# Expert weight streaming: load granularity, landing semaphores and the split's waits

A Trainium2 kernel in raw Bass, reviewed for correctness before it was run.

## The reference

~~~python
import jax, jax.numpy as jnp
from jax import lax
import numpy as np
D_MODEL = 1024
BATCH = 1
SEQ = 128
DEPTH = 2
DEC_BATCH = 1
DEC_SEQ = 256
PAST_LEN = 128
GRID_W = 64
N_MIX = (DEPTH + 1) // 2
N_CONV = DEPTH // 2
MLA_HEADS = 8
MLA_NOPE = 64
MLA_ROPE = 32
MLA_V = 64
Q_LORA = 384
KV_LORA = 256
ROPE_BASE = 10000.0
Q_BLOCK = 128
RET_HEADS = 8
RET_DK = 64
RET_DV = 64
RET_CHUNK = 128
EVEN_SPLITS = (Q_LORA, KV_LORA, MLA_ROPE, RET_HEADS * RET_DK, RET_HEADS * RET_DK,
               RET_HEADS * RET_DV, RET_HEADS * RET_DV)
IN_EVEN = sum(EVEN_SPLITS)
MIX_WIDTH = MLA_HEADS * MLA_V + RET_HEADS * RET_DV
CONV_W = 3
D_FF = 2816
N_EXPERTS = 8
TOP_K = 2
D_FF_EXPERT = 2816
ALPHA = (2.0 * DEPTH) ** 0.25
BETA = (8.0 * DEPTH) ** -0.25
kernel_name = 'hybrid_mla_retention_shortconv_diffusion_step'
def _layer_norm(x, g, b, eps=1e-5):
    xf = x.astype(jnp.float32)
    mu = jnp.mean(xf, -1, keepdims=True)
    var = jnp.mean(jnp.square(xf - mu), -1, keepdims=True)
    y = (xf - mu) * lax.rsqrt(var + eps)
    return (y * g.astype(jnp.float32) + b.astype(jnp.float32)).astype(x.dtype)
def _rms_norm(x, g, eps=1e-6):
    xf = x.astype(jnp.float32)
    y = xf * lax.rsqrt(jnp.mean(jnp.square(xf), -1, keepdims=True) + eps)
    return (y * g.astype(jnp.float32)).astype(x.dtype)
def _head_norm(x, eps=1e-5):
    xf = x.astype(jnp.float32)
    mu = jnp.mean(xf, -1, keepdims=True)
    var = jnp.mean(jnp.square(xf - mu), -1, keepdims=True)
    return (xf - mu) * lax.rsqrt(var + eps)
def _rope(x, cos, sin):
    xf = x.astype(jnp.float32)
    x1, x2 = xf[..., 0::2], xf[..., 1::2]
    out = jnp.stack([x1 * cos - x2 * sin, x1 * sin + x2 * cos], axis=-1)
    return out.reshape(x.shape).astype(x.dtype)
def _axial_angles(n_tok):
    rows = n_tok // GRID_W
    r, col = jnp.meshgrid(jnp.arange(rows, dtype=jnp.float32), jnp.arange(GRID_W, dtype=jnp.float32),
                          indexing='ij')
    r = r.reshape(-1)
    col = col.reshape(-1)
    n_freq = MLA_ROPE // 4
    freqs = 1.0 / (ROPE_BASE ** (jnp.arange(n_freq, dtype=jnp.float32) / n_freq))
    ang = jnp.concatenate([r[:, None] * freqs, col[:, None] * freqs], axis=-1)
    return jnp.cos(ang), jnp.sin(ang)
def _ret_angles(n_tok):
    theta = 1.0 / (10000.0 ** jnp.linspace(0.0, 1.0, RET_DK // 2, dtype=jnp.float32))
    ang = jnp.arange(n_tok, dtype=jnp.float32)[:, None] * theta
    return jnp.cos(ang), jnp.sin(ang)
def _split(x, sizes):
    idx = np.cumsum(np.array(sizes))[:-1].tolist()
    return jnp.split(x, idx, axis=-1)
def _modulation(cond, w_mod, b_mod):
    m = jax.nn.silu(cond) @ w_mod + b_mod
    return jnp.split(m[:, None, :], 6, axis=-1)
def _modulate(x, shift, scale):
    return x * (1.0 + scale) + shift
def _attention(q, k, v):
    B, Tq, H, dq = q.shape
    dv = v.shape[-1]
    nb = Tq // Q_BLOCK
    scale = dq ** -0.5
    qb = q.reshape(B, nb, Q_BLOCK, H, dq).transpose(1, 0, 2, 3, 4)
    def one_block(qblk):
        s = jnp.einsum('bqhd,bkhd->bhqk', qblk, k).astype(jnp.float32) * scale
        p = jax.nn.softmax(s, axis=-1).astype(v.dtype)
        return jnp.einsum('bhqk,bkhd->bqhd', p, v)
    out = lax.map(one_block, qb)
    return out.transpose(1, 0, 2, 3, 4).reshape(B, Tq, H, dv)
def _retention_scan(q, k, v, log_gamma, s0):
    B, T, H, _ = q.shape
    dv = v.shape[-1]
    C = RET_CHUNK
    n = T // C
    idx = jnp.arange(C, dtype=jnp.float32)
    diff = idx[:, None] - idx[None, :]
    decay_mat = jnp.where(diff >= 0, jnp.exp(jnp.maximum(diff, 0.0) * log_gamma[:, None, None]), 0.0)
    q_decay = jnp.exp((idx + 1.0) * log_gamma[:, None])
    k_decay = jnp.exp((C - 1.0 - idx) * log_gamma[:, None])
    c_decay = jnp.exp(C * log_gamma)
    def to_chunks(a):
        return a.astype(jnp.float32).reshape(B, n, C, H, a.shape[-1]).transpose(1, 0, 3, 2, 4)
    def step(S, qkv):
        qc, kc, vc = qkv
        scores = jnp.einsum('bhid,bhjd->bhij', qc, kc) * decay_mat
        inner = jnp.einsum('bhij,bhjv->bhiv', scores, vc)
        cross = jnp.einsum('bhid,bhdv->bhiv', qc, S) * q_decay[None, :, :, None]
        S = S * c_decay[None, :, None, None] + jnp.einsum('bhjd,bhjv->bhdv', kc * k_decay[None, :, :, None], vc)
        return S, inner + cross
    S_fin, out = lax.scan(step, s0.astype(jnp.float32), (to_chunks(q), to_chunks(k), to_chunks(v)))
    out = out.transpose(1, 0, 3, 2, 4).reshape(B, T, H, dv)
    return out, S_fin
def _retention(rq, rk, rv, rg, lg_f, lg_b, s0_f, s0_b):
    B, T = rq.shape[:2]
    yf, sf = _retention_scan(rq, rk, rv, lg_f, s0_f)
    yb, sb = _retention_scan(jnp.flip(rq, 1), jnp.flip(rk, 1), jnp.flip(rv, 1), lg_b, s0_b)
    y = _head_norm(yf + jnp.flip(yb, 1)).reshape(B, T, RET_HEADS * RET_DV).astype(rv.dtype)
    return y * jax.nn.silu(rg), sf.astype(rv.dtype), sb.astype(rv.dtype)
def _even_project(h, w_in, q_a_gain, kv_a_gain, w_q_b):
    B, T, _ = h.shape
    q_a, kv_a, k_pe, rq, rk, rv, rg = _split(h @ w_in, EVEN_SPLITS)
    q = (_rms_norm(q_a, q_a_gain) @ w_q_b).reshape(B, T, MLA_HEADS, MLA_NOPE + MLA_ROPE)
    ckv = _rms_norm(kv_a, kv_a_gain)
    rq = rq.reshape(B, T, RET_HEADS, RET_DK)
    rk = rk.reshape(B, T, RET_HEADS, RET_DK) * (RET_DK ** -0.5)
    rv = rv.reshape(B, T, RET_HEADS, RET_DV)
    return q, ckv, k_pe, rq, rk, rv, rg
def _mla_kv(ckv, k_pe, w_kv_b):
    B, T, _ = ckv.shape
    kv = (ckv @ w_kv_b).reshape(B, T, MLA_HEADS, MLA_NOPE + MLA_V)
    k_nope, v = kv[..., :MLA_NOPE], kv[..., MLA_NOPE:]
    k = jnp.concatenate([k_nope, jnp.broadcast_to(k_pe[:, :, None, :], (B, T, MLA_HEADS, MLA_ROPE))], axis=-1)
    return k, v
def _mix_context(h, w_in, q_a_gain, kv_a_gain, w_q_b, w_kv_b, lg_f, lg_b, w_out):
    B, L, _ = h.shape
    q, ckv, k_pe, rq, rk, rv, rg = _even_project(h, w_in, q_a_gain, kv_a_gain, w_q_b)
    k, v = _mla_kv(ckv, k_pe, w_kv_b)
    attn = _attention(q, k, v)
    zeros = jnp.zeros((B, RET_HEADS, RET_DK, RET_DV), jnp.float32)
    ret, sf, sb = _retention(rq, rk, rv, rg, lg_f, lg_b, zeros, zeros)
    y = jnp.concatenate([attn.reshape(B, L, MLA_HEADS * MLA_V), ret], axis=-1) @ w_out
    return y, ckv, k_pe, sf, sb
def _mix_latent(h, ckv_c, kpe_c, sf0, sb0, rope_cs, ret_cs, w_in, q_a_gain, kv_a_gain, w_q_b, w_kv_b,
                lg_f, lg_b, w_out):
    B, T, _ = h.shape
    q, ckv, k_pe, rq, rk, rv, rg = _even_project(h, w_in, q_a_gain, kv_a_gain, w_q_b)
    cos, sin = rope_cs
    q = jnp.concatenate([q[..., :MLA_NOPE], _rope(q[..., MLA_NOPE:], cos[:, None, :], sin[:, None, :])], axis=-1)
    k_pe = _rope(k_pe, cos, sin)
    k_l, v_l = _mla_kv(ckv, k_pe, w_kv_b)
    k_c, v_c = _mla_kv(ckv_c, kpe_c, w_kv_b)
    attn = _attention(q, jnp.concatenate([k_c, k_l], axis=1), jnp.concatenate([v_c, v_l], axis=1))
    rcos, rsin = ret_cs
    rq = _rope(rq, rcos[:, None, :], rsin[:, None, :])
    rk = _rope(rk, rcos[:, None, :], rsin[:, None, :])
    ret, _, _ = _retention(rq, rk, rv, rg, lg_f, lg_b, sf0, sb0)
    return jnp.concatenate([attn.reshape(B, T, MLA_HEADS * MLA_V), ret], axis=-1) @ w_out
def _short_conv(h, w_in, conv_w, w_out):
    b_gate, c_gate, u = jnp.split(h @ w_in, 3, axis=-1)
    z = c_gate * u
    zp = jnp.pad(z, ((0, 0), (1, 1), (0, 0)))
    y = zp[:, :-2] * conv_w[0] + zp[:, 1:-1] * conv_w[1] + zp[:, 2:] * conv_w[2]
    return (b_gate * y) @ w_out
def _swiglu(h, w_gate, w_up, w_down):
    return (jax.nn.silu(h @ w_gate) * (h @ w_up)) @ w_down
def _moe(h, router_w, router_b, exp_gate, exp_up, exp_down):
    logits = (h @ router_w).astype(jnp.float32) + router_b.astype(jnp.float32)
    top_val, top_idx = lax.top_k(logits, TOP_K)
    wts = jax.nn.softmax(top_val, axis=-1)
    combine = jnp.sum(jax.nn.one_hot(top_idx, N_EXPERTS, dtype=jnp.float32) * wts[..., None], axis=-2)
    combine = combine.astype(h.dtype)
    y = jnp.zeros_like(h)
    for e in range(N_EXPERTS):
        y = y + combine[..., e:e + 1] * _swiglu(h, exp_gate[e], exp_up[e], exp_down[e])
    return y
def setup_inputs(seed: int = 0) -> dict:
    key = jax.random.key(seed)
    ks = jax.random.split(key, 32)
    f32 = jnp.float32
    D = D_MODEL
    def nrm(i, shape, scale):
        return jax.random.normal(ks[i], shape, f32) * scale
    heads = np.arange(RET_HEADS, dtype=np.float32)
    decay_logit = jnp.asarray(np.log(2.0 ** (5.0 + heads) - 1.0), dtype=f32)
    return {
        'x_prompt': nrm(0, (BATCH, SEQ, D), 1.0),
        'x_sample': nrm(1, (DEC_BATCH, DEC_SEQ, D), 1.0),
        'c': nrm(2, (DEC_BATCH, D), 1.0),
        'cache_ckv': nrm(3, (DEC_BATCH, N_MIX, PAST_LEN, KV_LORA), 1.0),
        'cache_kpe': nrm(4, (DEC_BATCH, N_MIX, PAST_LEN, MLA_ROPE), 1.0),
        'state_ret_fwd': nrm(5, (DEC_BATCH, N_MIX, RET_HEADS, RET_DK, RET_DV), 0.5),
        'state_ret_bwd': nrm(6, (DEC_BATCH, N_MIX, RET_HEADS, RET_DK, RET_DV), 0.5),
        'c_ctx': nrm(7, (D,), 1.0),
        'w_mod': nrm(8, (DEPTH, D, 6 * D), D ** -0.5),
        'b_mod': nrm(9, (DEPTH, 6 * D), 0.02),
        'ln_g': 1.0 + nrm(10, (DEPTH, 2, D), 0.02),
        'ln_b': nrm(11, (DEPTH, 2, D), 0.02),
        'w_in_mix': nrm(12, (N_MIX, D, IN_EVEN), D ** -0.5),
        'q_a_gain': 1.0 + nrm(13, (N_MIX, Q_LORA), 0.02),
        'kv_a_gain': 1.0 + nrm(14, (N_MIX, KV_LORA), 0.02),
        'w_q_b': nrm(15, (N_MIX, Q_LORA, MLA_HEADS * (MLA_NOPE + MLA_ROPE)), Q_LORA ** -0.5),
        'w_kv_b': nrm(16, (N_MIX, KV_LORA, MLA_HEADS * (MLA_NOPE + MLA_V)), KV_LORA ** -0.5),
        'ret_decay_fwd': decay_logit[None, :] + nrm(17, (N_MIX, RET_HEADS), 0.1),
        'ret_decay_bwd': decay_logit[None, :] + nrm(18, (N_MIX, RET_HEADS), 0.1),
        'w_out_mix': nrm(19, (N_MIX, MIX_WIDTH, D), BETA * MIX_WIDTH ** -0.5),
        'w_in_conv': nrm(20, (N_CONV, D, 3 * D), D ** -0.5),
        'conv_w': nrm(21, (N_CONV, CONV_W, D), CONV_W ** -0.5),
        'w_out_conv': nrm(22, (N_CONV, D, D), BETA * D ** -0.5),
        'ffn_gate': nrm(23, (N_MIX, D, D_FF), D ** -0.5),
        'ffn_up': nrm(24, (N_MIX, D, D_FF), D ** -0.5),
        'ffn_down': nrm(25, (N_MIX, D_FF, D), BETA * D_FF ** -0.5),
        'router_w': nrm(26, (N_CONV, D, N_EXPERTS), D ** -0.5),
        'router_b': nrm(27, (N_CONV, N_EXPERTS), 0.01),
        'exp_gate': nrm(28, (N_CONV, N_EXPERTS, D, D_FF_EXPERT), D ** -0.5),
        'exp_up': nrm(29, (N_CONV, N_EXPERTS, D, D_FF_EXPERT), D ** -0.5),
        'exp_down': nrm(30, (N_CONV, N_EXPERTS, D_FF_EXPERT, D), BETA * D_FF_EXPERT ** -0.5),
    }
def reference(x_prompt, x_sample, c, cache_ckv, cache_kpe, state_ret_fwd, state_ret_bwd,
              c_ctx, w_mod, b_mod, ln_g, ln_b,
              w_in_mix, q_a_gain, kv_a_gain, w_q_b, w_kv_b, ret_decay_fwd, ret_decay_bwd, w_out_mix,
              w_in_conv, conv_w, w_out_conv,
              ffn_gate, ffn_up, ffn_down,
              router_w, router_b, exp_gate, exp_up, exp_down):
    n_lat = x_sample.shape[1]
    rope_cs = _axial_angles(n_lat)
    ret_cs = _ret_angles(n_lat)
    xp, xs = x_prompt, x_sample
    ckv_new, kpe_new, sf_new, sb_new = [], [], [], []
    for layer in range(DEPTH):
        j = layer // 2
        mp = _modulation(c_ctx[None], w_mod[layer], b_mod[layer])
        ms = _modulation(c, w_mod[layer], b_mod[layer])
        hp = _modulate(xp, mp[0], mp[1])
        hs = _modulate(xs, ms[0], ms[1])
        if layer % 2 == 0:
            lg_f = jax.nn.log_sigmoid(ret_decay_fwd[j].astype(jnp.float32))
            lg_b = jax.nn.log_sigmoid(ret_decay_bwd[j].astype(jnp.float32))
            yp, ckv, kpe, sf, sb = _mix_context(hp, w_in_mix[j], q_a_gain[j], kv_a_gain[j], w_q_b[j],
                                                w_kv_b[j], lg_f, lg_b, w_out_mix[j])
            ys = _mix_latent(hs, cache_ckv[:, j], cache_kpe[:, j], state_ret_fwd[:, j], state_ret_bwd[:, j],
                             rope_cs, ret_cs, w_in_mix[j], q_a_gain[j], kv_a_gain[j], w_q_b[j], w_kv_b[j],
                             lg_f, lg_b, w_out_mix[j])
            ckv_new.append(ckv)
            kpe_new.append(kpe)
            sf_new.append(sf)
            sb_new.append(sb)
        else:
            yp = _short_conv(hp, w_in_conv[j], conv_w[j], w_out_conv[j])
            ys = _short_conv(hs, w_in_conv[j], conv_w[j], w_out_conv[j])
        xp = _layer_norm(ALPHA * xp + mp[2] * yp, ln_g[layer, 0], ln_b[layer, 0])
        xs = _layer_norm(ALPHA * xs + ms[2] * ys, ln_g[layer, 0], ln_b[layer, 0])
        hp = _modulate(xp, mp[3], mp[4])
        hs = _modulate(xs, ms[3], ms[4])
        if layer % 2 == 0:
            fp = _swiglu(hp, ffn_gate[j], ffn_up[j], ffn_down[j])
            fs = _swiglu(hs, ffn_gate[j], ffn_up[j], ffn_down[j])
        else:
            fp = _moe(hp, router_w[j], router_b[j], exp_gate[j], exp_up[j], exp_down[j])
            fs = _moe(hs, router_w[j], router_b[j], exp_gate[j], exp_up[j], exp_down[j])
        xp = _layer_norm(ALPHA * xp + mp[5] * fp, ln_g[layer, 1], ln_b[layer, 1])
        xs = _layer_norm(ALPHA * xs + ms[5] * fs, ln_g[layer, 1], ln_b[layer, 1])
    new_ckv = jnp.stack(ckv_new, axis=1)
    new_kpe = jnp.stack(kpe_new, axis=1)
    new_ret_fwd = jnp.stack(sf_new, axis=1)
    new_ret_bwd = jnp.stack(sb_new, axis=1)
    return (xp, xs, new_ckv, new_kpe, new_ret_fwd, new_ret_bwd)
_drawn_inputs = setup_inputs
def setup_inputs(seed=0):
    import zlib
    import numpy as np
    out = dict(_drawn_inputs(seed))
    spreads = {}
    factors = {'cache_ckv': 4.302,
     'cache_kpe': 6.37,
     'state_ret_fwd': 3.557,
     'state_ret_bwd': 3.571,
     'q_a_gain': 8.0,
     'kv_a_gain': 2.914,
     'router_b': 6.16}
    for name, (base, spread) in spreads.items():
        noise = np.random.default_rng([zlib.crc32(name.encode()), seed]).standard_normal(out[name].shape)
        drawn = base * np.exp(spread * noise) if base else spread * noise
        out[name] = __import__('jax').numpy.asarray(drawn.astype(out[name].dtype))
    for name, factor in factors.items():
        out[name] = (out[name] * factor).astype(out[name].dtype)
    return out
~~~

## The kernel before

This version passed the check below.

Parts that the change does not touch are left out, as marked.

~~~python
from contextlib import ExitStack
import numpy as np
import concourse.bass as bass
from concourse import mybir
from concourse.bass import ds
F32 = mybir.dt.float32
F32R = mybir.dt.float32r
I32 = mybir.dt.int32
ALU = mybir.AluOpType
ACT = mybir.ActivationFunctionType
AX = mybir.AxisListType.X
P = 128
D = 1024
KD = D // P
TILES = 3
T_ALL = TILES * P
PAST = 128
Q_LORA, KV_LORA, ROPE, NOPE, HEADS, DV = 384, 256, 32, 64, 8, 64
HD = HEADS * DV
KQ, KKV = Q_LORA // P, KV_LORA // P
IN_EVEN = Q_LORA + KV_LORA + ROPE + 4 * HD
FF = 2816
N_EXP = 8
GRID_W = 64
ALPHA = (2.0 * 2) ** 0.25
ATT_SCALE = float(NOPE + ROPE) ** -0.5
RET_SCALE = float(DV) ** -0.5
LN_EPS, RMS_EPS = 1e-5, 1e-6
C_Q, C_KV, C_PE = 0, Q_LORA, Q_LORA + KV_LORA
C_RQ = C_PE + ROPE
C_RK, C_RV, C_RG = C_RQ + HD, C_RQ + 2 * HD, C_RQ + 3 * HD
PROJ_CHUNKS = [(0, C_RQ // 2), (C_RQ // 2, C_RQ // 2), (C_RQ, 512), (C_RK, 512), (C_RV, 512), (C_RG, 512)]
RET_CHUNKS = range(2, 6)
UNIT = 2048
RAW = 3
SPLIT = 3
AHEAD = 2
PAIR = 256
PAIRS = FF // PAIR
PHASE_PAIRS = [range(0, 6), range(6, PAIRS)]
PHASE_DOWN = [[2] * len(p) for p in PHASE_PAIRS]
WIDE = 2 * PAIR
CHUNK_PAIRS = [(0, 1), (2, 3), (4, 5), (6, 7), (8, 9), (10,)]
PHASE_CHUNKS = [range(0, 3), range(3, 6)]
CHUNKS = len(CHUNK_PAIRS)
FFN_UNITS = 3 * PAIRS
GATHER_AT = FFN_UNITS - 5
MOD_CHUNKS = [(layer, v, h) for layer in (0, 1) for v in range(6) for h in (0, 1)]
MOD_FIRST = [0, 1, 2, 3]
MOD_IN_PROJ = [6, 7]
MOD_AFTER_PROJ = [8, 9]
MOD_AFTER_MLA = [12]
MOD_IN_RET = [4, 5, 13, 14]
MOD_MID = MOD_AFTER_MLA + MOD_IN_RET
MOD_IN_FFN = {15: 10, 17: 11, 30: 15}
MOD_LN1 = 16
MOD_IN_CONV = {1: 17, 3: 18, 5: 19, 7: 20, 9: 21}
MOD_LAST = [22, 23]
MOD_ORDER = (MOD_FIRST + MOD_IN_PROJ + MOD_AFTER_PROJ + MOD_MID + list(MOD_IN_FFN.values()) + [MOD_LN1]
             + list(MOD_IN_CONV.values()) + MOD_LAST)
GATES = (4, 5, 10, 11, 16, 17)
MOD_POSTS = [sum(2 if MOD_CHUNKS[g][1] % 3 == 2 else 1 for g in MOD_ORDER[:i]) for i in range(len(MOD_ORDER) + 1)]
GATE_PLACE = [MOD_ORDER.index(g) for g in (4, 10, 16, 22)]
def _stream():
    out, at = [], {}
    def add(name, n, key=None):
        at[name if key is None else (name, key)] = len(out)
        out.extend((name, key, i) for i in range(n))
    def mods(chunks):
        for g in chunks:
            add("mod", 2, g)
    mods(MOD_FIRST)
    for c in (0, 1):
        add("proj", 1, (c, 0))
        mods(MOD_IN_PROJ[c:c + 1])
        add("proj", 1, (c, 1))
    mods(MOD_AFTER_PROJ)
    add("kv", 1), add("qb", 1), add("qa", 1)
    mods(MOD_AFTER_MLA)
    for c in RET_CHUNKS:
        for h in (0, 1):
            add("proj", 1, (c, h))
    mods(MOD_IN_RET)
    add("out0", 4)
    for u in range(FFN_UNITS):
        if u in MOD_IN_FFN:
            mods([MOD_IN_FFN[u]])
# ... lines 88 to 96 left out
STREAM, AT = _stream()
U_MOE = len(STREAM)
# ... lines 99 to 104 left out
R_COND, R_QG, R_CONVW, R_BMOD = 0, 16, 19, 43
def _constants():
# ... lines 107 to 109 left out
    parts["ident"] = np.eye(P, dtype=np.float32)
    parts["iota"] = np.broadcast_to(col, (P, P)).astype(np.float32)
    sel = np.zeros((P, 2, P), np.float32)
    sel[[0, 32], 0] = 1.0
    sel[[64, 96], 1] = 1.0
    parts["selrow"] = sel.reshape(P, -1)
    parts["selcol"] = np.ascontiguousarray(sel[:, :, 0])
    parts["decay_at"] = np.stack([i + 1, P - 1 - i, i, P - i], 1)
    parts["rank8"] = np.broadcast_to(100.0 - np.arange(8, dtype=np.float32), (P, 8)).astype(np.float32)
    parts["row8"] = np.broadcast_to(T_ALL * np.arange(8, dtype=np.float32), (P, 8)).astype(np.float32)
    parts["token"] = np.stack([i + P * n for n in range(TILES)], 1)
    parts["mhalf"] = np.full((P, 8), -0.5, np.float32)
    def tables(cos, sin):
        n = cos.shape[1]
        c = np.ones((TILES, P, 2 * n), np.float32)
        s = np.zeros((TILES, P, 2 * n), np.float32)
        c[1:] = np.repeat(cos, 2, axis=1).reshape(2, P, 2 * n)
        s[1:, :, 0::2] = -sin.reshape(2, P, n)
        s[1:, :, 1::2] = sin.reshape(2, P, n)
        return (a.transpose(1, 0, 2).reshape(P, -1) for a in (c, s))
    tok = np.arange(2 * P)
    n_freq = ROPE // 4
    freqs = (1.0 / (np.float32(10000.0) ** (np.arange(n_freq, dtype=np.float32) / n_freq))).astype(np.float32)
    r, c = (tok // GRID_W).astype(np.float32), (tok % GRID_W).astype(np.float32)
    ang = np.concatenate([r[:, None] * freqs, c[:, None] * freqs], -1)
    parts["cos_q"], parts["sin_q"] = tables(np.cos(ang), np.sin(ang))
    theta = (1.0 / (np.float32(10000.0) ** np.linspace(0.0, 1.0, DV // 2, dtype=np.float32))).astype(np.float32)
    ang = tok.astype(np.float32)[:, None] * theta
    ret_tables = np.concatenate(list(tables(np.cos(ang), np.sin(ang))), 1)
    ranks = np.concatenate([(row < col).astype(np.float32), np.ones((P, P), np.float32)], 1)
    at, cols = 0, {}
    for k, v in parts.items():
        cols[k] = (at, at + v.shape[1])
        at += v.shape[1]
    masks = np.concatenate([np.maximum(col - row, 0), np.maximum(row - col, 0),
                            (col >= row), (row >= col)], 1).astype(np.float32)
    return np.concatenate(list(parts.values()), 1).astype(np.float32), cols, masks, ret_tables, ranks
CONST, CONST_AT, MASKS, RET_TABLES, RANKS = _constants()
def weight_unit(w, n, expert=None):
    def halves(mat, c0, width, k0, nk):
        half = (nk + 1) // 2
        src = mat.rearrange("(k p) n -> p k n", p=P)
        return [(b - a, src[:, k0 + a:k0 + b, c0:c0 + width]) for a, b in ((0, half), (half, nk))]
    def rows(mat, k0):
        src = mat.rearrange("(k p) n -> p k n", p=P)
        return [(1, src[:, k0 + a:k0 + a + 1, :]) for a in (0, 1)]
    def ffn(gate, up, down, i):
        for phase in (0, 1):
            pairs, downs = PHASE_PAIRS[phase], PHASE_DOWN[phase]
            if i < 2 * len(pairs):
                chunk = CHUNK_PAIRS[PHASE_CHUNKS[phase][i // 4]]
                c, k0 = chunk[0] * PAIR, 4 * (i % 2)
                if len(chunk) == 2:
                    return halves((gate, up)[i % 4 // 2], c, WIDE, k0, 4)
                return [(4, m.rearrange("(k p) n -> p k n", p=P)[:, k0:k0 + 4, c:c + PAIR]) for m in (gate, up)]
            i -= 2 * len(pairs)
            if i < len(downs):
                return rows(down, 2 * pairs[0] + 2 * i)
            i -= len(downs)
    if n >= U_MOE:
        return ffn(w["exp_gate"][0][expert], w["exp_up"][0][expert], w["exp_down"][0][expert], n - U_MOE)
    name, key, i = STREAM[n]
    if name == "mod":
        layer, v, half = MOD_CHUNKS[key]
        return halves(w["w_mod"][layer], (2 * v + half) * 512, 512, 4 * i, 4)
    if name == "proj":
        c0, width = PROJ_CHUNKS[key[0]]
        return halves(w["w_in_mix"][0], c0, width, 4 * key[1], 4)
    if name == "kv":
        return rows(w["w_kv_b"][0], 0)
    if name == "qa":
        return halves(w["w_q_b"][0], 0, HD, 0, KQ)
    if name == "qb":
        return halves(w["w_q_b"][0], HD, HEADS * ROPE, 0, KQ)
    if name == "ffn":
        return ffn(w["ffn_gate"][0], w["ffn_up"][0], w["ffn_down"][0], key)
    if name == "conv":
        return halves(w["w_in_conv"][0], (1, 2, 0)[key[1]] * D + key[0] * 256, 256, 0, KD)
    return rows(w["w_out_mix" if name == "out0" else "w_out_conv"][0], 2 * i)
def unit_parts(n):
    name, key, _ = STREAM[n] if n < U_MOE else ("moe", None, 0)
    first, words = {"qa": (2 * HD, KQ * HD), "qb": (2 * HEADS * ROPE, KQ * HEADS * ROPE)}.get(name, (UNIT // 2, UNIT))
    if name == "proj":
        first, words = (c * PROJ_CHUNKS[key[0]][1] for c in (2, 4))
    return slice(0, first), slice(first, words)
def build(nc, t, outs):
    ctx = ExitStack()
    with ctx:
        sems = {}
        def sem(name):
            if name not in sems:
                sems[name] = ctx.enter_context(nc.semaphore(name))
            return sems[name]
        KB = 1024
# ... lines 204 to 206 left out
        ctx.enter_context(nc.sbuf_tensor("arena", [P, (arena_bytes - 64) // 4], F32))
# ... lines 208 to 221 left out
        R_X = region(12 * KB)
        X = place("X", [P, TILES, D], F32, R_X)
        R_H, R_G, R_P, R_Y = region(24 * KB), region(24 * KB), region(36 * KB), region(12 * KB)
        R_S = region(9 * KB)
        CONST_PLACE = region(4 * CONST.shape[1] + (-4 * CONST.shape[1]) % 32)
        const = place("const", [P, CONST.shape[1]], F32, CONST_PLACE)
        R_GATE = region(8 * KB)
        gate_bc = place("gate_bc", [P, 2, D], F32, R_GATE)
        R_COND_T = region(4 * KB)
# ... lines 231 to 294 left out
        Y = place("Y", [P, TILES, D], F32, R_Y)
# ... lines 296 to 302 left out
        h_dram = nc.dram_tensor("h_rows", [T_ALL, D], F32).ap()
        y_dram = nc.dram_tensor("y_rows", [N_EXP * T_ALL, D], F32).ap()
        E = place("E", [P, 2, 3 * P], F32, R_Y, 6 * KB)
        ET = place("ET", [P, 2, 3 * P], F32, R_Y, 9 * KB)
        ckv_c = place("ckv_c", [P, KV_LORA], F32, R_S, 0)
        kv_gain = place("kv_gain", [P, KV_LORA], F32, R_S, 1 * KB)
        junk = place("junk", [P, Q_LORA], F32, R_G, 3 * KB)
        prod_dense = place("prod_dense", [P, 3, WIDE], F32, R_G, 18 * KB)
        prod_exp = place("prod_exp", [P, 2, WIDE], F32, R_S)
        prod_exp_more = place("prod_exp_more", [P, 1, WIDE], F32, R_COND_T, 1536)
        sel = place("sel", [P, TILES, P], F32R, R_COND_T)
        ret_s = place("ret_s", [P, 2, 4, P], F32, R_S)
        rank_tab = place("rank_tab", [P, 2, P], F32, R_P, 26 * KB)
        ln_rows_late = place("ln_rows_late", [P, 2, D], F32, R_P, 27 * KB)
        posm = own("posm", [P, TILES, N_EXP + 1])
        wt = own("wt", [P, 2, TILES])
        y_at = own("y_at", [P, 2, TILES], I32)
        row_at = own("row_at", [P, 1], I32)
        counts = own("counts", [P, N_EXP], I32)
        rtr_w = own("rtr_w", [P, KD, N_EXP])
        rt_bias = own("rt_bias", [P, N_EXP])
        stats = own("stats", [P, TILES, 2, 6])
        mv = own("mv", [P, TILES, 4])
        den = own("den", [P, TILES, HEADS])
        mx = own("mx", [P, 2, 2])
        ps = ctx.enter_context(nc.psum_tensor("ps", [P, 8, 512], F32))
        block = ctx.enter_context(nc.Block())
        def val(k, per, e):
            return k if e is None else e * per + k
        def act_split(act, n, e=None):
            s = n % SPLIT
            if n >= SPLIT:
                act.wait_ge(sem("w_used"), val(n - SPLIT + 1, FFN_UNITS, e))
            for part, cols in enumerate(unit_parts(n)):
                act.wait_ge(sem(f"raw_landed{n % RAW}_{part}"), val(16 * (n // RAW + 1), 16 * FFN_UNITS // RAW, e))
                nc.scalar.copy(w_hi[:, s, cols], raw[:, n % RAW, cols]).then_inc(sem("w_hi_ready"), 1)
        def dve_split(dve, n, e=None):
            s = n % SPLIT
            for part, cols in enumerate(unit_parts(n)):
                dve.wait_ge(sem("w_hi_ready"), val(2 * n + part + 1, 2 * FFN_UNITS, e))
                nc.vector.tensor_tensor(w_lo[:, s, cols], raw[:, n % RAW, cols], w_hi[:, s, cols].bitcast(F32),
                                        ALU.subtract).then_inc(sem("w_ready"), 1)
        def splitter(one):
            done = [0]
            def upto(n, ahead=AHEAD):
                while done[0] < min(n + ahead + 1, U_MOE + AHEAD + 1):
                    one(done[0])
                    done[0] += 1
            return upto
        class Routed:
            def __init__(self, eng, kind, name):
                self.eng, self.kind, self.name = eng, kind, name
                self.entry = eng.mark_branch_hint_location()
                self.counts = [eng.alloc_register(f"{name}_count{e}") for e in range(N_EXP)]
                self.behind = [eng.alloc_register(f"{name}_{what}") for what in ("tiles", "parts")]
                for e in range(N_EXP):
                    eng.reg_load(self.counts[e], counts[0:1, e:e + 1])
                for reg in self.behind:
                    eng.reg_mov(reg, 0)
            def so_far(self):
                return (self.eng.snap(self.behind[0], min_val=0, max_val=3 * N_EXP),
                        self.eng.snap(self.behind[1], min_val=0, max_val=3 * N_EXP))
            def add(self, tiles):
                self.eng.reg_add(self.behind[0], self.behind[0], tiles)
                self.eng.reg_add(self.behind[1], self.behind[1], (0, 2, 3)[tiles - 1])
            def by_tiles(self, e, expert):
                eng, name = self.eng, self.name
                count, (tiles0, parts0) = self.counts[e], self.so_far()
# ... lines 371 to 378 left out
                with nc.body(f"{name}_more{e}", valid_engines=[self.kind]):
# ... lines 380 to 382 left out
                    with eng.Else():
                        expert(3, e, tiles0, parts0)
                        self.add(3)
                    eng.nop()
                    eng.br(f"{name}_next{e}")
                nc.switch_bb(f"{name}_next{e}")
        def split_in_loop(eng, one, u, e):
            if u + AHEAD < FFN_UNITS:
                if u:
                    one(eng, U_MOE + u + AHEAD, e)
            elif e < N_EXP - 1:
                one(eng, U_MOE + u + AHEAD, e)
        class Weights:
            def __init__(self, pe, n, e=None):
                pe.wait_ge(sem("w_ready"), val(2 * n + 2, 2 * FFN_UNITS, e))
                self.hi, self.lo = w_hi[:, n % SPLIT, :], w_lo[:, n % SPLIT, :]
            def used(self, ins):
                ins.then_inc(sem("w_used"), 1)
        def product3(out, a, b, start, stop):
            nc.tensor.matmul(out, a[0], b[0], start=start, stop=False)
            nc.tensor.matmul(out, a[0], b[1], start=False, stop=False)
            return nc.tensor.matmul(out, a[1], b[0], start=False, stop=stop)
        def hidden(e):
            if e is None:
                return [prod_dense[:, i, :] for i in range(TILES)]
            return [prod_exp[:, 0, :], prod_exp[:, 1, :], prod_exp_more[:, 0, :]]
        def mod_sums(g):
            if g in MOD_MID:
                return proj[:, 2, 0:HD]
            return m4_last[MOD_LAST.index(g)][:, :] if g in MOD_LAST else m4[:, :]
        def gate_parts(g):
            return [x[:, :] for x in (m4_mid if g in MOD_MID else m4_parts)]
        ckv_dst, kpe_dst = outs[2], outs[3]
        @block.sync
        def _(sp):
            def load(n, e=None):
                for (nk, src), (part, cols) in zip(weight_unit(t, n, e), enumerate(unit_parts(n))):
                    if n >= RAW:
                        parts = part + 1 if cols.stop <= unit_parts(n - RAW)[part].stop else 2
                        sp.wait_ge(sem("w_ready"), val(2 * (n - RAW) + parts, 2 * FFN_UNITS, e))
                    dst = raw[:, n % RAW, cols].rearrange("p (k n) -> p k n", k=nk)
                    sp.dma_start(dst, src).then_inc(sem(f"raw_landed{n % RAW}_{part}"), 16)
            def rows(at, n, part, src, name="rows_in"):
                sp.dma_start(vec_rows[at:at + n, part, :], src).then_inc(sem(name), 16)
            rows(0, 8, 0, t["c_ctx"].rearrange("(r n) -> r n", n=P), "cond_in")
            rows(8, 8, 0, t["c"].rearrange("b (r n) -> (b r) n", n=P), "cond_in")
            sp.dma_start(const[:, :], t["const"]).then_inc(sem("const_in"), 16)
            load(0)
            rows(R_QG, 3, 0, t["q_a_gain"].rearrange("b (r n) -> (b r) n", n=P))
            rows(R_CONVW, 24, 0, t["conv_w"].rearrange("a b (r n) -> (a b r) n", n=P))
            rows(R_BMOD, 48, 0, t["b_mod"][0].rearrange("(r n) -> r n", n=P))
            rows(0, 48, 1, t["b_mod"][1].rearrange("(r n) -> r n", n=P))
            rows(48, 32, 1, t["ln_g"].rearrange("l s (r n) -> (l s r) n", n=P))
            rows(80, 32, 1, t["ln_b"].rearrange("l s (r n) -> (l s r) n", n=P))
            for n in range(1, U_MOE):
                load(n)
            for e in range(N_EXP):
                for u in range(FFN_UNITS):
                    load(U_MOE + u, e)
            for i in range(TILES):
                sp.wait_ge(sem(f"y_ready{i}"), 1)
                dst = outs[0][0] if i == 0 else outs[1][0, (i - 1) * P:i * P, :]
                sp.dma_start(dst, X[:, i, :]).then_inc(sem("y_stored"), 16)
            sp.wait_ge(sem("y_stored"), 16 * TILES)
        def rope(tt, chain, dst, src, cos, sin, tmp):
            chain(tt(tmp[..., 0::2], src[..., 1::2], sin[..., 0::2], ALU.mult))
            chain(tt(tmp[..., 1::2], src[..., 0::2], sin[..., 1::2], ALU.mult))
            chain(tt(dst, src, cos, ALU.mult))
            return tt(dst, dst, tmp, ALU.add)
        @block.gpsimd
        def _(pool):
            step = [0]
            def chain(ins):
                step[0] += 1
                ins.then_inc(sem("pool_step"), 1)
                pool.wait_ge(sem("pool_step"), step[0])
            def get(dst, src, name):
                pool.dma_start(dst, src).then_inc(sem(name), 16)
            pool.wait_ge(sem("w_used"), 3)
            get(X[:, 0, :], t["x_prompt"][0], "x_in")
            get(X[:, 1:3, :], t["x_sample"][0].rearrange("(t p) d -> p t d", p=P), "x_in")
            pool.wait_ge(sem("w_used"), 2 * len(MOD_FIRST))
            get(lg[:, 0:8], t["ret_decay_fwd"].broadcast_to([P, 8]), "dec_in")
            get(lg[:, 8:16], t["ret_decay_bwd"].broadcast_to([P, 8]), "dec_in")
            get(ckv_c[:, :], t["cache_ckv"][0, 0], "cache_in")
            get(kv_gain[:, :], t["kv_a_gain"].broadcast_to([P, KV_LORA]), "cache_in")
            get(ret_tab[:, :, :, :], t["ret_tables"].rearrange("p (a i d) -> p a i d", a=2, i=TILES), "ret_tab_in")
            get(rtr_w[:, :, :], t["router_w"][0].rearrange("(k p) n -> p k n", p=P), "rtr_in")
            get(rt_bias[:, :], t["router_b"].broadcast_to([P, N_EXP]), "rtr_in")
            pool.wait_ge(sem("hT_ready"), 2 * TILES)
            get(kpe4[:, 3, 0, :], t["cache_kpe"][0, 0], "kpe_in")
            pool.wait_ge(sem("rms_ms"), 1)
# ... lines 475 to 479 left out
            for which, c0 in enumerate((C_RQ, C_RK)):
                for i in range(TILES):
# ... lines 482 to 487 left out
                    pool.wait_ge(sem("ret_roped"), which * TILES + i + 1)
            pool.wait_ge(sem("ret_proj_in"), TILES * len(RET_CHUNKS))
            pool.wait_ge(sem("att_done"), TILES)
            get(mask_c[:, :, :], t["masks"].rearrange("p (a n) -> p a n", a=4), "mask_in")
# ... lines 492 to 502 left out
            for k in range(4):
# ... lines 504 to 506 left out
                elif k == 3:
                    pool.wait_ge(sem("h_landed"), 16)
                    for e in range(1, N_EXP):
                        pool.wait_ge(sem("row_ready"), e)
                        pool.indirect_dma_start(g_rows[:, :], None, h_dram, bass.IndirectOffsetOnAxis(row_at[:, 0:1], 0)
                                                ).then_inc(sem("rows_landed"), 16)
                    pool.wait_ge(sem("w_used"), U_MOE + (N_EXP - 1) * FFN_UNITS + 1)
                else:
                    pool.wait_ge(sem("x_full"), TILES * k)
# ... lines 516 to 546 left out
        def _(pe):
# ... lines 548 to 562 left out
            def mod_post(g, conds=(0, 1)):
# ... lines 564 to 568 left out
                if g in GATES:
                    pe.wait_ge(sem("selrow_ready"), 1)
                    pe.wait_ge(sem("m4_lo"), GATES.index(g) + 1)
                    hi, lo = gate_parts(g)
                    for cond in (0, 1):
# ... lines 574 to 582 left out
                else:
# ... lines 584 to 586 left out
                    last.then_inc(sem("post_ready"), 1)
            def modulations(chunks, flush=False):
                for g in chunks:
                    if pending:
# ... lines 591 to 642 left out
            def turn_bank():
# ... lines 644 to 647 left out
                return 6 + (turned - 1) % 2
            pe.wait_ge(sem("post_done"), MOD_POSTS[MOD_ORDER.index(MOD_AFTER_MLA[0])])
            pe.wait_ge(sem("cache_in"), 32)
            pe.wait_ge(sem("ckv_ready"), TILES)
# ... lines 652 to 728 left out
            def scores(m):
# ... lines 730 to 737 left out
                product3(out, [x[rr, h // 4, own_q] for x in qRT], [x[rr, keys] for x in kpeT],
                         False, True).then_inc(sem("s_ready"), 1)
            def turn_e(m):
                i, h = items[m]
# ... lines 742 to 747 left out
            def values(m):
                i, h = items[m]
                pe.wait_ge(sem("eT_ready"), m + 1)
                if h == 0:
                    if i == 0:
                        pe.wait_ge(sem("m4_ready"), MOD_ORDER.index(MOD_AFTER_MLA[0]) + 1)
                    elif i == 1:
                        pe.wait_ge(sem("post_done"), MOD_POSTS[MOD_ORDER.index(MOD_AFTER_MLA[0]) + 1])
                    else:
                        pe.wait_ge(sem("att_done"), 1)
# ... lines 758 to 786 left out
            for m in range(len(items) + 2):
# ... lines 788 to 799 left out
                next(fill)
            pe.wait_ge(sem("ret_proj_in"), TILES * len(RET_CHUNKS))
            pe.wait_ge(sem("att_done"), TILES)
            pe.wait_ge(sem("ret_roped"), 2 * TILES)
# ... lines 804 to 880 left out
            def turn_mix(chunks):
                for k in chunks:
# ... lines 883 to 887 left out
                    last.then_inc(sem("mix_turned"), 1)
            pe.wait_ge(sem("post_done"), MOD_POSTS[MOD_ORDER.index(MOD_IN_FFN[15])])
            turn_mix(range(4))
            def down(src, widths, unit, acc, tiles, first, last_phase, ready, e=None, by_tile=False, between=lambda: None):
                def block(w, i, k, kk):
                    for half in (0, 1):
# ... lines 894 to 945 left out
            turn_x(1, (1,))
            def ffn(src, unit, tiles, e, before_unit=lambda u: None, before_tile=lambda u, i: None,
                    after_unit=lambda u: None, after_phase=lambda phase: None, between=lambda: None):
                pairs0, chunks0 = (0, 0) if e is None else (PAIRS, CHUNKS)
# ... lines 950 to 953 left out
                def turn_prod(c):
                    pe.wait_ge(sem("prod_ready"), val(chunks0 + min(c // 2, CHUNKS - 1) + 1, per_chunk, e))
                    cols = c % 2 * PAIR
                    prev = c - 1 if tiles == 3 else c - 2
                    if e is None and c == PHASE_PAIRS[1][0]:
                        pe.wait_ge(sem("post_done"), MOD_POSTS[MOD_ORDER.index(MOD_IN_FFN[30])])
                    if pairs0 + prev >= 0 and prev >= 0:
                        pe.wait_ge(sem("pT_lo"), val(pairs0 + prev + 1, per, e))
                    for i in range(tiles):
                        b = (7 if i == 2 else 6) if tiles == 3 else 6 + c % 2
# ... lines 964 to 968 left out
                for phase in (0, 1):
                    pairs = PHASE_PAIRS[phase]
                    waiting = []
                    for c in PHASE_CHUNKS[phase]:
                        wide = len(CHUNK_PAIRS[c]) == 2
                        if c > PHASE_CHUNKS[phase][0]:
                            pe.wait_ge(sem("sg_ready"), val(chunks0 + c, per_chunk, e))
                        def halves(w, q, i):
                            half, b = q % 2, q // 2 * tiles + i
# ... lines 978 to 1007 left out
                    if not single:
                        pe.wait_ge(sem("prod_ready"), val(chunks0 + c + 1, per_chunk, e))
                    def ready(k):
                        if k % 2 == 0:
                            pe.wait_ge(sem("pT_lo"), val(pairs0 + pairs[0] + k // 2 + 1, per, e))
                    for d_ in down(prodT, PHASE_DOWN[phase], lambda j, u=u: unit(u + j), acc, tiles, phase == 0 or not single,
                                   phase == 1 or not single, ready, e, by_tile=e is None and phase == 1,
# ... lines 1015 to 1024 left out
            def dense_mods(u):
                if u - 1 in MOD_IN_FFN and pending:
                    finish()
                if u in MOD_IN_FFN:
                    pe.wait_ge(sem("pT_lo"), len(PHASE_PAIRS[0]) if u < 20 else PAIRS)
                    begin(MOD_IN_FFN[u])
            def dense_input(u, i):
# ... lines 1032 to 1127 left out
            pe.wait_ge(sem("post_done"), MOD_POSTS[-1])
            def expert(tiles, e, tiles0, parts0):
                bank = 6 if tiles == 3 else 4
                pe.wait_ge(sem("g_hi"), tiles0 * 2 + 2)
# ... lines 1132 to 1141 left out
                def between(u):
# ... lines 1143 to 1146 left out
                    elif u == (GATHER_AT if tiles == 3 else GATHER_AT - 2):
                        if tiles == 3:
                            pe.wait_ge(sem("pT_lo"), val(PAIRS + PAIRS, PAIRS, e))
                        next_rows(tiles0 + tiles, bank)
                    elif u == GATHER_AT + 2:
# ... lines 1152 to 1164 left out
        def _(act):
# ... lines 1166 to 1171 left out
            def mod_copy(g):
                act.wait_ge(sem("w_used"), AT["mod", g] + 2)
                dst = gate_parts(g)[0] if g in GATES else mod_sums(g)
                nc.scalar.copy(dst, ps[:, 6, :]).then_inc(sem("m4_ready"), 1)
            def modulations(chunks):
                for g in chunks:
                    split(AT["mod", g])
                    split(AT["mod", g] + 1)
                    mod_copy(g)
            def modulate(norm, shift, scale, dst=None):
                for n in range(2 * TILES):
                    i, half = n // 2, n % 2
# ... lines 1184 to 1208 left out
            modulations(MOD_FIRST)
            act.wait_ge(sem("post_done"), MOD_POSTS[len(MOD_FIRST)])
            modulate(0, 0, 1)
            act.wait_ge(sem("const_in"), 16)
            nc.scalar.copy(selrow[:, :, :], cst("selrow").rearrange("p (c n) -> p c n", c=2)).then_inc(sem("selrow_ready"), 1)
            for c, (c0, width) in enumerate(PROJ_CHUNKS[:2]):
# ... lines 1215 to 1218 left out
                act.wait_ge(sem("w_used"), n + 1)
                nc.scalar.copy(proj[:, :, c0:c0 + width], ps[:, c * 3:c * 3 + 3, 0:width]).then_inc(sem("proj_in"), 1)
                if c == 0:
                    act.wait_ge(sem("lsig_in"), 1)
# ... lines 1223 to 1272 left out
            def ret_proj_in(m):
# ... lines 1274 to 1282 left out
                nc.scalar.activation(proj[:, i, c0:c0 + HD], ps[:, i, :], ACT.Silu if c0 == C_RG else ACT.Copy,
                                     scale=RET_SCALE if c0 == C_RK else 1.0).then_inc(sem("ret_proj_in"), 1)
            for m in range(TILES * HEADS):
                i, h = m // HEADS, m % HEADS
# ... lines 1287 to 1349 left out
            def ffn(unit, tiles, e, splits, after_phase):
# ... lines 1351 to 1353 left out
                def hidden_hi(c):
                    act.wait_ge(sem("pT_turned"), val(pairs0 + c + 1, per, e))
                    k = 2 * (c - PHASE_PAIRS[0 if c < 6 else 1][0])
                    for i in range(tiles):
# ... lines 1358 to 1363 left out
                for phase in (0, 1):
                    waiting = []
                    for c in PHASE_CHUNKS[phase]:
                        wide = len(CHUNK_PAIRS[c]) == 2
                        for q in range(4 if wide else 2):
# ... lines 1369 to 1372 left out
                            if q == 1:
                                act.wait_ge(sem("w_used"), val(unit(u - 1) + 1, FFN_UNITS, e))
                                n = WIDE if wide else PAIR
                                for i in range(tiles):
# ... lines 1377 to 1453 left out
            route = Routed(act, mybir.EngineType.Activation, "act")
            def expert(tiles, e, tiles0, parts0):
                bank = 6 if tiles == 3 else 4
                if tiles > 1:
# ... lines 1458 to 1465 left out
                def stage(phase, u):
# ... lines 1467 to 1470 left out
                    if tiles == 1 or phase == 0:
                        act.wait_ge(sem("w_used"), val(expert_unit(u), FFN_UNITS, e))
                    for s in range(tiles):
                        out = Y[:, s, :].rearrange("p (a n) -> p a n", a=2)
# ... lines 1475 to 1489 left out
        def _(dve):
# ... lines 1491 to 1499 left out
            def gate_lo(g):
                if g not in low_part_done:
                    hi, lo = gate_parts(g)
                    dve.wait_ge(sem("m4_ready"), MOD_ORDER.index(g) + 1)
                    tt(lo, ps[:, 6, :], hi.bitcast(F32), ALU.subtract).then_inc(sem("m4_lo"), 1)
                    low_part_done.add(g)
            def mod_out(g, conds=(0, 1)):
# ... lines 1507 to 1519 left out
                else:
# ... lines 1521 to 1524 left out
                    slot = 4 * layer + 2 * (v // 3) + v % 3
                    stt(mod_col[:, slot, 4 * half:4 * half + 4, :], src, float(v % 3), b, ALU.add, ALU.add).then_inc(sem("post_done"), 1)
            pending = []
            def modulations(chunks, flush=False):
                for g in chunks:
                    split(AT["mod", g])
# ... lines 1531 to 1551 left out
            def input_lo(norm, i):
                for half in (0, 1):
                    n = 2 * i + half
                    part = (slice(None), slice(4 * half, 4 * half + 4), slice(i * P, (i + 1) * P))
                    dve.wait_ge(sem("hT_hi"), 2 * TILES * norm + n + 1)
                    tt(hT[1][part], hf[:, n % 2, :, :], hT[0][part].bitcast(F32), ALU.subtract).then_inc(sem("hT_ready"), 1)
            def layer_norm(k, summed, ready):
                halves = lambda ap: ap.rearrange("p (a n) -> p a n", a=2)
# ... lines 1560 to 1610 left out
            for g, (src, o) in enumerate(((cond_hi, 0), (cond_lo, 0), (cond_hi, 8), (cond_lo, 8))):
                nc.vector.tensor_copy(st_cond[:, :, 32 * g:32 * g + 32],
                                      src[:, o:o + 8].bitcast(F32).unsqueeze(2).broadcast_to([P, KD, 32])).then_inc(sem("cond_ready"), 1)
            split(0)
            dve.wait_ge(sem("cols_done"), 2)
# ... lines 1616 to 1731 left out
            attended(TILES - 1)
            dve.wait_ge(sem("ret_proj_in"), TILES * len(RET_CHUNKS))
            def split_mod(g):
                split(AT["mod", g])
                split(AT["mod", g] + 1)
            heads = lambda ap: ap.rearrange("p (h d) -> p h d", h=HEADS)
            over = lambda j: dec[:, j, :].unsqueeze(2).broadcast_to([P, HEADS, DV])
            def decayed(out, i, c0, j, done):
                tt(out, heads(proj[:, i, c0:c0 + HD]), over(j), ALU.mult).then_inc(sem(done), 1)
            def mask_part(part):
                h4 = slice(4 * part, 4 * part + 4)
                over_h = lambda j: mask_c[:, j:j + 1, :].broadcast_to([P, 4, P])
                dve.wait_ge(sem("mask_exp"), 4 * part + 4)
                chain(tt(mask[:, h4, :], mask[:, h4, :], over_h(2), ALU.mult))
                chain(tt(mask_b[:, h4, :], mask_b[:, h4, :], over_h(3), ALU.mult))
# ... lines 1747 to 1817 left out
            def ffn(unit, tiles, e, splits, after_phase):
# ... lines 1819 to 1821 left out
                def hidden_lo(c):
                    dve.wait_ge(sem("pT_hi"), val(pairs0 + c + 1, per, e))
                    k = 2 * (c - PHASE_PAIRS[0 if c < 6 else 1][0])
                    for i in range(tiles):
# ... lines 1826 to 1832 left out
                for phase in (0, 1):
                    waiting = []
                    for c in PHASE_CHUNKS[phase]:
# ... lines 1836 to 1841 left out
                        waiting = list(CHUNK_PAIRS[c])
                        dve.wait_ge(sem("sg_ready"), val(chunks0 + c + 1, per_chunk, e))
                        dve.wait_ge(sem("w_used"), val(unit(u - 1) + 1, FFN_UNITS, e))
                        for i in range(tiles):
                            up = ps[:, tiles + i, :] if wide else ps[:, i, PAIR:2 * PAIR]
# ... lines 1847 to 1855 left out
            def dense_phase(phase, u):
                if phase == 0:
# ... lines 1858 to 1860 left out
                    mod_out(MOD_IN_FFN[17])
                    dve.wait_ge(sem("post_done"), MOD_POSTS[MOD_ORDER.index(MOD_IN_FFN[30])])
                    dve.wait_ge(sem("x_full"), TILES)
                    for i in range(TILES):
# ... lines 1865 to 1943 left out
            R = lambda j: rt[:, j, :, :]
# ... lines 1945 to 1999 left out
            route = Routed(dve, mybir.EngineType.DVE, "dve")
            def expert(tiles, e, tiles0, parts0):
                bank = 6 if tiles == 3 else 4
                if tiles > 1:
# ... lines 2004 to 2026 left out
                def way_back(phase, u):
                    if tiles == 1 or phase == 0:
                        return
                    dve.wait_ge(sem("w_used"), val(expert_unit(u), FFN_UNITS, e))
                    for s in range(tiles):
                        dve.wait_ge(sem("y_part"), parts0 + (s + 1))
# ... lines 2033 to 2044 left out
_OUTS = [((1, 128, 1024), "float32"), ((1, 256, 1024), "float32"), ((1, 1, 128, 256), "float32"),
         ((1, 1, 128, 32), "float32"), ((1, 1, 8, 64, 64), "float32"), ((1, 1, 8, 64, 64), "float32")]
def kernel(**inputs):
# ... lines 2048 to 2057 left out
    for name, a in arrays.items():
        feed[f"in_{name}"] = a
        t[name] = nc.dram_tensor(f"in_{name}", a.shape, mybir.dt.from_np(a.dtype), kind="ExternalInput").ap()
    outs = [nc.dram_tensor(f"out_{i}", s, mybir.dt.from_np(np.dtype(d)), kind="ExternalOutput").ap()
# ... lines 2062 to 2066 left out
~~~

## The change

In the routed-expert phase, each 2048-word weight unit now arrives in one DMA instead of two halves, which gives larger transfers and fewer DMA issues. Units 26 and 27 of each expert hold a gate block and an up block from two different matrices, so they keep two DMAs. The first DMA of every unit still signals the slot's `raw_landed…_0`, the second DMA of a narrow unit signals a new `narrow_landed`, and the ScalarE split waits to match. The dense stream is left as it was.

~~~diff
--- before.py
+++ after.py
@@ -44,8 +44,9 @@
 PHASE_CHUNKS = [range(0, 3), range(3, 6)]
 CHUNKS = len(CHUNK_PAIRS)
 FFN_UNITS = 3 * PAIRS
 GATHER_AT = FFN_UNITS - 5
+NARROW = (26, 27)
 MOD_CHUNKS = [(layer, v, h) for layer in (0, 1) for v in range(6) for h in (0, 1)]
 MOD_FIRST = [0, 1, 2, 3]
 MOD_IN_PROJ = [6, 7]
 MOD_AFTER_PROJ = [8, 9]
@@ -144,16 +145,16 @@
     masks = np.concatenate([np.maximum(col - row, 0), np.maximum(row - col, 0),
                             (col >= row), (row >= col)], 1).astype(np.float32)
     return np.concatenate(list(parts.values()), 1).astype(np.float32), cols, masks, ret_tables, ranks
 CONST, CONST_AT, MASKS, RET_TABLES, RANKS = _constants()
-def weight_unit(w, n, expert=None):
+def weight_unit(w, n, expert=None, whole=False):
     def halves(mat, c0, width, k0, nk):
         half = (nk + 1) // 2
         src = mat.rearrange("(k p) n -> p k n", p=P)
-        return [(b - a, src[:, k0 + a:k0 + b, c0:c0 + width]) for a, b in ((0, half), (half, nk))]
+        return [(b - a, src[:, k0 + a:k0 + b, c0:c0 + width]) for a, b in (((0, nk),) if whole else ((0, half), (half, nk)))]
     def rows(mat, k0):
         src = mat.rearrange("(k p) n -> p k n", p=P)
-        return [(1, src[:, k0 + a:k0 + a + 1, :]) for a in (0, 1)]
+        return [(2, src[:, k0:k0 + 2, :])] if whole else [(1, src[:, k0 + a:k0 + a + 1, :]) for a in (0, 1)]
     def ffn(gate, up, down, i):
         for phase in (0, 1):
             pairs, downs = PHASE_PAIRS[phase], PHASE_DOWN[phase]
             if i < 2 * len(pairs):
@@ -333,9 +334,14 @@
             s = n % SPLIT
             if n >= SPLIT:
                 act.wait_ge(sem("w_used"), val(n - SPLIT + 1, FFN_UNITS, e))
             for part, cols in enumerate(unit_parts(n)):
-                act.wait_ge(sem(f"raw_landed{n % RAW}_{part}"), val(16 * (n // RAW + 1), 16 * FFN_UNITS // RAW, e))
+                if n >= U_MOE and part:
+                    more, u = divmod(n - U_MOE, FFN_UNITS)
+                    if u in NARROW:
+                        act.wait_ge(sem("narrow_landed"), 16 * (len(NARROW) * ((e or 0) + more) + NARROW.index(u) + 1))
+                else:
+                    act.wait_ge(sem(f"raw_landed{n % RAW}_{part}"), val(16 * (n // RAW + 1), 16 * FFN_UNITS // RAW, e))
                 nc.scalar.copy(w_hi[:, s, cols], raw[:, n % RAW, cols]).then_inc(sem("w_hi_ready"), 1)
         def dve_split(dve, n, e=None):
             s = n % SPLIT
             for part, cols in enumerate(unit_parts(n)):
@@ -414,8 +420,16 @@
             return [x[:, :] for x in (m4_mid if g in MOD_MID else m4_parts)]
         ckv_dst, kpe_dst = outs[2], outs[3]
         @block.sync
         def _(sp):
+            def load_whole(u, e):
+                n = U_MOE + u
+                sp.wait_ge(sem("w_ready"), val(2 * (n - RAW) + 2, 2 * FFN_UNITS, e))
+                parts = weight_unit(t, n, e, whole=u not in NARROW)
+                each = UNIT // len(parts)
+                for part, (nk, src) in enumerate(parts):
+                    dst = raw[:, n % RAW, part * each:(part + 1) * each].rearrange("p (k n) -> p k n", k=nk)
+                    sp.dma_start(dst, src).then_inc(sem("narrow_landed" if part else f"raw_landed{n % RAW}_0"), 16)
             def load(n, e=None):
                 for (nk, src), (part, cols) in zip(weight_unit(t, n, e), enumerate(unit_parts(n))):
                     if n >= RAW:
                         parts = part + 1 if cols.stop <= unit_parts(n - RAW)[part].stop else 2
@@ -437,9 +451,9 @@
             for n in range(1, U_MOE):
                 load(n)
             for e in range(N_EXP):
                 for u in range(FFN_UNITS):
-                    load(U_MOE + u, e)
+                    load_whole(u, e)
             for i in range(TILES):
                 sp.wait_ge(sem(f"y_ready{i}"), 1)
                 dst = outs[0][0] if i == 0 else outs[1][0, (i - 1) * P:i * P, :]
                 sp.dma_start(dst, X[:, i, :]).then_inc(sem("y_stored"), 16)
~~~

## The check

The check is the build for the chip, then a run in the instruction-level simulator with its race detector on. The run must end, and the outputs must be finite and agree with the reference within bounds. The ways it can end:

A. it passes
B. a data race: two accesses to the same memory (SBUF, PSUM or DRAM) that nothing orders, a PSUM bank conflict among them
C. a semaphore race: a wait that different increments can meet, or an increment or clear that is not ordered with a wait and can change what the wait sees
D. deadlock or hang: instructions wait on each other for ever, whether the build finds the cycle, the simulator stops, or the run times out
E. NaN or inf turns up in an output or on the way
F. wrong values: finite, but they differ from the reference by more than the check allows
G. a read of memory that was never written or still holds another tile's data, or an access out of bounds
H. the build refuses the kernel: no space, an operand or instruction that the hardware rules do not allow, or a check of the builder such as low-precision accumulation
I. the chip stops the program with an error

## The review, before the run

**Narrow indices.** `FFN_UNITS` is 33. Phase 0 takes units 0–11 (gate/up) and 12–17 (down). Phase 1 takes 18–27 (gate/up) and 28–32 (down). Within phase 1, `PHASE_CHUNKS[1][i // 4]` reaches the single-pair chunk `(10,)` at i = 8 and 9, which are units 26 and 27. `NARROW = (26, 27)` is right.

**Shapes.** A wide unit is 4 × 512 and a down unit is 2 × 1024. Both fill `raw[:, slot, 0:2048]` with one source, `each = 2048`. A narrow unit has two parts of 4 × 256 with `each = 1024`, which matches `unit_parts` for n ≥ `U_MOE`. The source patterns stay three-dimensional with 128 partitions outermost. Safe.

**Slot reuse.** `load_whole` waits `w_ready` at `2 * (n - RAW) + 2`, so both DVE subtractions of the slot's former unit are complete. Each subtraction waited on `w_hi_ready`, so ScalarE's reads are finished too. For u < 3 in expert 0 the former unit is the tail of `STREAM`. For e ≥ 1 the `66 * e` offset lands on the previous expert's last units. Safe.

**`raw_landed…_0`.** Every unit still adds 16 to it. 33 is divisible by 3, so the slots repeat and the per-expert step of 176 holds. The next load on a slot is issued only after the previous unit was split, so one DMA per semaphore is in flight.

**Part 1 of whole units.** There is no wait of its own, but ScalarE waited on part 0 just before, and that now covers all 2048 words. `raw_landed…_1` is neither incremented nor awaited in this phase. Safe.

**Deadlock.** Waiting for both old halves delays a load slightly. The split of n − 3 never depends on load n, so there is no cycle. `divmod` handles the lookahead units past 32, and `e=None` reaches only units 0–2.

**`narrow_landed` deserves the least trust.** Its totals are right: 32 per expert, with waits at `16 * (2e + 1)` for unit 26 and `16 * (2e + 2)` for unit 27. The question is whether the first wait can be met only by unit 26's DMA.

SP issues unit 26's second DMA after unit 23 has been split, and unit 27's after unit 24 has been split. Neither of those conditions shows that unit 26 has landed. With three raw slots, both DMAs can be outstanding, and both add 16 to the same semaphore.

For expert 0, ScalarE waits for 16 and then reads `raw[:, slot26, 1024:2048]`. Ten increments from unit 26 plus six from unit 27 also make 16. ScalarE's wait on unit 26's `raw_landed…_0` covers only the gate half. It says nothing about the up half.

Issuing both from SP does not help. The Trainium skill's page "DMA: Bandwidth & Descriptors" says that DMAs on one queue do not complete in FIFO order. It also says that two DMAs in flight on one semaphore can satisfy an intermediate wait early, and it advises one semaphore per in-flight slot. The wait for unit 27 is sound because it needs both totals. The wait for unit 26 is not.

The old code avoided this by naming its semaphores per slot and per part. Where other loads visibly share a semaphore, as with `cache_in` and `y_stored`, the visible wait is for the full total. A per-slot narrow semaphore would have kept the discipline.

In a simulated run the two transfers may well finish in order, so the values would probably be correct and finite. The complaint should come from the race detector, about a wait that different increments can meet. The remaining doubt is whether the detector treats DMAs of one queue as ordered, in which case everything else checks out. If it reported the raw bytes instead of the semaphore, it would be a data race.

**Numerics.** The hi/lo split and the products are unchanged.

Chances: A 24, B 6, C 64, D 2, E 0, F 1, G 1, H 1, I 1.

Forecast: C.

## The result

The version failed with a semaphore race.

~~~text
SemaphoreRace: Activation (I-30579) waits for semaphore $110 narrow_landed >= 16, which can be met by SP (I-686) (incremented it to 16) and also by SP (I-689) (incremented it to 32): on hardware the wait may pass after either.
~~~

## The repair

A later version passed the same check. Against the failing version:

~~~diff
--- before.py
+++ after.py
@@ -332,19 +332,19 @@
             return k if e is None else e * per + k
         def act_split(act, n, e=None):
             s = n % SPLIT
             if n >= SPLIT:
                 act.wait_ge(sem("w_used"), val(n - SPLIT + 1, FFN_UNITS, e))
             for part, cols in enumerate(unit_parts(n)):
                 if n >= U_MOE and part:
                     more, u = divmod(n - U_MOE, FFN_UNITS)
                     if u in NARROW:
-                        act.wait_ge(sem("narrow_landed"), 16 * (len(NARROW) * ((e or 0) + more) + NARROW.index(u) + 1))
+                        act.wait_ge(sem(f"narrow_landed{u}"), 16 * ((e or 0) + more + 1))
                 else:
                     act.wait_ge(sem(f"raw_landed{n % RAW}_{part}"), val(16 * (n // RAW + 1), 16 * FFN_UNITS // RAW, e))
                 nc.scalar.copy(w_hi[:, s, cols], raw[:, n % RAW, cols]).then_inc(sem("w_hi_ready"), 1)
         def dve_split(dve, n, e=None):
             s = n % SPLIT
             for part, cols in enumerate(unit_parts(n)):
                 dve.wait_ge(sem("w_hi_ready"), val(2 * n + part + 1, 2 * FFN_UNITS, e))
                 nc.vector.tensor_tensor(w_lo[:, s, cols], raw[:, n % RAW, cols], w_hi[:, s, cols].bitcast(F32),
                                         ALU.subtract).then_inc(sem("w_ready"), 1)
@@ -422,19 +422,19 @@
         @block.sync
         def _(sp):
             def load_whole(u, e):
                 n = U_MOE + u
                 sp.wait_ge(sem("w_ready"), val(2 * (n - RAW) + 2, 2 * FFN_UNITS, e))
                 parts = weight_unit(t, n, e, whole=u not in NARROW)
                 each = UNIT // len(parts)
                 for part, (nk, src) in enumerate(parts):
                     dst = raw[:, n % RAW, part * each:(part + 1) * each].rearrange("p (k n) -> p k n", k=nk)
-                    sp.dma_start(dst, src).then_inc(sem("narrow_landed" if part else f"raw_landed{n % RAW}_0"), 16)
+                    sp.dma_start(dst, src).then_inc(sem(f"narrow_landed{u}" if part else f"raw_landed{n % RAW}_0"), 16)
             def load(n, e=None):
                 for (nk, src), (part, cols) in zip(weight_unit(t, n, e), enumerate(unit_parts(n))):
                     if n >= RAW:
                         parts = part + 1 if cols.stop <= unit_parts(n - RAW)[part].stop else 2
                         sp.wait_ge(sem("w_ready"), val(2 * (n - RAW) + parts, 2 * FFN_UNITS, e))
                     dst = raw[:, n % RAW, cols].rearrange("p (k n) -> p k n", k=nk)
                     sp.dma_start(dst, src).then_inc(sem(f"raw_landed{n % RAW}_{part}"), 16)
             def rows(at, n, part, src, name="rows_in"):
                 sp.dma_start(vec_rows[at:at + n, part, :], src).then_inc(sem(name), 16)
~~~

## Which parts matter

Each of these was run through the same check:

- only the part of the repair at lines 341 to 341 (from `act.wait_ge(sem("narrow_landed"), 16 * (len(NARROW) * ((e or 0) + more`) of the failing version: deadlocked ("DeadlockException: Deadlock detected! / simulate(): machine quiescent with 44 timeline(s) still parked — deadlock: /   core 0 I-1320: parked on SemWait { wait: SyncWait { sync_type: semaphore, id: 147, ant_name: Some("row_ready"), wait_mode: sem_ge_imm, wait_value: Some(1), wait_reg: None }, receive_overhead_ns: 8 }")
- only the part of the repair at lines 431 to 431 (from `sp.dma_start(dst, src).then_inc(sem("narrow_landed" if part else f"raw`) of the failing version: deadlocked ("DeadlockException: Deadlock detected! / simulate(): machine quiescent with 44 timeline(s) still parked — deadlock: /   core 0 I-1320: parked on SemWait { wait: SyncWait { sync_type: semaphore, id: 148, ant_name: Some("row_ready"), wait_mode: sem_ge_imm, wait_value: Some(1), wait_reg: None }, receive_overhead_ns: 8 }")

## Why

**The lines.** The change routes the second DMA of units 26 and 27 to one shared semaphore: `sp.dma_start(dst, src).then_inc(sem("narrow_landed" if part else f"raw_landed{n % RAW}_0"), 16)`. ScalarE then waits on running totals: `16 * (len(NARROW) * ((e or 0) + more) + NARROW.index(u) + 1)`.

**The wait in the message.** With `len(NARROW)` equal to 2, the expression is 16 only for expert 0 and unit 26: 16 * (2 * 0 + 0 + 1). Expert 0, unit 27 waits for 32. Expert 1, unit 26 waits for 48. So `narrow_landed >= 16` guards the up half of unit 26 in expert 0. The number does not say which of the tile-count branches holds I-30579.

**The two increments.** In SP's program order the first increment of the semaphore is unit 26's second DMA and the second is unit 27's. These are the increments to 16 (I-686) and to 32 (I-689). The gap of three fits one `wait_ge` and two DMAs for unit 27.

**Nothing orders them.**
- SP issues unit 26 once unit 23 has been split, and unit 27 once unit 24 has been split, because of `sp.wait_ge(sem("w_ready"), val(2 * (n - RAW) + 2, 2 * FFN_UNITS, e))`.
- The split of unit 24 does not depend on unit 26 having landed. Both second DMAs can therefore be in flight while ScalarE stands at its wait for unit 26.
- ScalarE's earlier wait on `raw_landed…_0` covers only unit 26's first DMA, the gate half.
- If a mix of the two makes 16, the wait passes and ScalarE copies columns 1024 to 2047 of unit 26's raw slot too early.

By the same arithmetic the unit 26 wait of every later expert has the same weakness. The message reports one wait only.

**The repair.** It gives each narrow unit its own semaphore, `f"narrow_landed{u}"`, on both the DMA and the wait, and waits for `16 * ((e or 0) + more + 1)`. Each semaphore now gets one DMA per expert. The next expert's DMA on it is issued only after the slot's previous unit in that expert has been split. That split comes after ScalarE has passed the earlier wait. No second increment can then meet the wait, so the repair adds the missing guarantee and does not merely silence the check.

**Both lines are needed.**
- With only the wait changed, ScalarE comes to `narrow_landed26`. SP's DMA line still increments `narrow_landed`, so no instruction anywhere increments the awaited semaphore.
- With only the DMA changed, ScalarE comes to `narrow_landed`, which nothing increments any more.

Both partial runs deadlocked. The one parked instruction that the text prints waits for `row_ready` >= 1. The printed line of that form is GpSimd's `pool.wait_ge(sem("row_ready"), e)`, whose first value is 1. Reading it as a consequence of the stalled weight stream is an inference, because the lines that increment `row_ready` are left out.

**Not involved.** The `whole` argument, the single-DMA loads, the dropped waits on `raw_landed…_1` and the choice `NARROW = (26, 27)` all stay in the version that passed.

**Not settled.** The message does not show whether this version's outputs were right in the simulator. No chip run is shown.

## On a chip

It can do harm: ScalarE could build `w_hi` from words of an earlier unit still lying in the raw slot, which would give wrong or less accurate weights and no error. This rests on the Trainium skill's page "DMA: Bandwidth & Descriptors", which says that completion is not guaranteed to be FIFO per issuing engine and reports stale partitions in one test program on trn2 when two in-flight DMAs shared a semaphore. How often it would happen in this kernel is not run.

## The review in hindsight

The review forecast C and named the right wait and both increments. The step that decided it was asking what gates each DMA's issue: "Neither of those conditions shows that unit 26 has landed. With three raw slots, both DMAs can be outstanding, and both add 16 to the same semaphore." It did not stop at the totals, which are correct (32 per expert). It also ruled out the two apparent protections: the `raw_landed…_0` wait, which covers only the gate half, and SP's program order.

Its example of ten increments plus six is a finer-grained picture than the message's, which speaks of either whole increment meeting the wait. The cause is the same. Its suggestion of a separate narrow semaphore per slot is close to the per-unit semaphores that passed.

The review called unit 27's wait sound "because it needs both totals" without adding that the next expert's unit 26 cannot be issued before that wait has passed. That step is needed for the claim and it does hold, so the conclusion stands.

## What to carry to other kernels

When a change merges several DMA completions onto one semaphore, correct totals are not enough. For each intermediate wait, find what delays the next DMA on that semaphore; if it can be issued before the wait has passed and before anything has shown its issuer that the earlier one has landed, the wait does not prove that the earlier one has landed. Where a wait does not take the full total of the transfers that can be in flight, give each of them its own semaphore, and rename the increment and the wait together: either half alone deadlocked here.
